# Two-layer decoder with modulation, attention, spatial gating, convolution and feed-forward

A Trainium2 kernel in raw Bass, and a series of changes to it. Each change is traced through the code, then its result is given.

SP streams weight units of four K tiles through the four `raw` slots, and the Scalar engine rounds each unit into `whi` while the Vector engine keeps the remainder in `wlo`. The Tensor engine multiplies both parts with the split activations in `h` or `act`, and each output tile goes out through `half` to `z`, `gu` or `xt`. Beside this work SP loads pieces of the modulation weights into the four `ada` slots. The Vector engine sums a group's eight pieces in `acc`, `reduce_ada` folds the 128 partitions with matmuls against `ones`, and `keep_mod` stores four columns of `mod`. Counting semaphores such as `lo_ready`, `ada_step`, `acc_ready`, `red_done`, `tile_done` and `tile_free` carry the order between the engines, and also within one engine.

## The inputs

The reference program's inputs, by name, type and shape:

~~~text
x: float32 [1, 256, 2048]
c: float32 [1, 2048]
positions: int32 [1, 256]
ada_w: float32 [2, 2048, 12288]
ada_b: float32 [2, 12288]
norm_mix: float32 [2, 2048]
norm_ffn: float32 [2, 2048]
ab_w_in: float32 [1, 2048, 5632]
sgu_w: float32 [1, 4, 128, 128]
sgu_b: float32 [1, 4, 128]
ab_w_out: float32 [1, 2048, 2048]
conv_w_in: float32 [1, 2048, 6144]
conv_w: float32 [1, 3, 2048]
conv_w_out: float32 [1, 2048, 2048]
ffn_w_gate: float32 [2, 2048, 5632]
ffn_w_up: float32 [2, 2048, 5632]
ffn_w_down: float32 [2, 5632, 2048]
final_norm: float32 [2048]
~~~

## The kernel

This version passes the check below. Parts that the changes do not touch are left out, as marked.

~~~python
from contextlib import ExitStack
import numpy as np
import concourse.bass as bass
from concourse import mybir
F32 = mybir.dt.float32
F32R = mybir.dt.float32r
I32 = mybir.dt.int32
ALU = mybir.AluOpType
ACT = mybir.ActivationFunctionType
AX_X = mybir.AxisListType.X
P = 128
D = 2048
S = 256
KT = D // P
HEADS = 12
GROUPS = 4
D_FF = 5632
MIX_TILES = 5632 // P
CHUNKS = D_FF // 512
SCALE = float(P) ** -0.5
EPS = 1e-6
ROPE_DIM = 32
ROPE_THETA = 500000.0
MASKED = -1e30
BRANCHES = ((128, 1), (512, 4), (2048, 16))
HALF_PI = float(np.pi / 2)
SIN_MAX = 3.1415925
TWO_PI_A = 6.28125
TWO_PI_B = round((2 * np.pi - TWO_PI_A) * 2**19) / 2**19
TWO_PI_C = 2 * np.pi - TWO_PI_A - TWO_PI_B
ROUND = 12582912.0
RAW = 4
PAIR = 2
BANKS = 8
COLS = 512
ADA_SLOTS = 4
PIECES = KT // 2
ADA_GROUPS = 6 * D // COLS
SH_M, SC_M, G_M, SH_F, SC_F, G_F = range(6)
# ... lines 40 to 45 left out
NORM_BANK = 7
ROPE_ORDER = [b + 6 * s for b in range(6) for s in range(2)]
def mod_column(layer, which, n):
    return 6 * KT * layer + KT * which + n
def decoder_kernel(nc, xT, c_col, pos, ada_w, ada_b, g_mix, g_ffn, w_in, sgu_w, sgu_b, w_out,
                   conv_in, conv_w, conv_out, ff_gate, ff_up, ff_down, g_fin, rope_const, ident_in,
                   mask_in, outT):
    with ExitStack() as ctx:
        def sb(name, shape, dt=F32):
            return ctx.enter_context(nc.sbuf_tensor(name, shape, dt))
        def sems(names):
            return [ctx.enter_context(nc.semaphore(n)) for n in names.split()]
        x = sb("x", [P, KT, S])
        h = sb("h", [P, KT, 2 * S], F32R)
        z = sb("z", [P, 48, S])
        raw = sb("raw", [P, RAW, 4, COLS])
        whi = [sb(f"whi{s}", [P, 4, COLS], F32R) for s in range(PAIR)]
        wlo = [sb(f"wlo{s}", [P, 4, COLS], F32R) for s in range(PAIR)]
        ada = sb("ada", [P, ADA_SLOTS, 2, COLS])
        acc = sb("acc", [P, 2, COLS])
        scratch = sb("scratch", [P, 2048])
        half = scratch[:, 0:1024].rearrange("p (s t) -> p s t", s=4)
        xt = scratch[:, 1024:2048].rearrange("p (s t) -> p s t", s=4)
        act = sb("act", [P, 4, 2 * S], F32R)
        gu = sb("gu", [P, 2, 2, S])
        rstd = sb("rstd", [P, S])
        mod = sb("mod", [P, 12 * KT])
        adab = sb("adab", [P, 12 * KT])
        gain = sb("gain", [P, 5, KT])
        gsc = sb("gsc", [P, KT])
        cact = sb("cact", [P, KT])
        cwt = sb("cwt", [P, 3, KT])
        eps = sb("eps", [P, 2])
        ones = sb("ones", [P, P])
        ident = sb("ident", [P, P])
        mask = sb("mask", [P, 3 * P])
        rc = sb("rc", [ROPE_DIM, 2 + ROPE_DIM])
        tables = sb("tables", [ROPE_DIM + 1, 2 * S])
# ... lines 84 to 99 left out
        ps = ctx.enter_context(nc.psum_tensor("ps", [P, BANKS, COLS], F32))
# ... lines 101 to 119 left out
        N_CONST = 9
        def rows(w):
            return w.rearrange("(t p) n -> p t n", p=P)
        def layer_rows(w):
            return w.rearrange("l (t p) n -> l p t n", p=P)
# ... lines 125 to 128 left out
        def _(sp):
            def load_unit(u, r, pieces, first=False):
                if not first:
                    sp.wait_ge(lo_ready, u - RAW + 1)
                for dst, src in pieces:
                    sp.dma_start(dst, src).then_inc(raw_loaded[r], 32 // len(pieces))
            def load_ada(j, layer, col, q0, q1, first=False):
                for q in range(q0, q1):
                    if not (first and q < ADA_SLOTS):
                        sp.wait_ge(ada_step, 2 * (PIECES * j + q - ADA_SLOTS + 1))
                    sp.dma_start(ada[:, q % ADA_SLOTS], ada_v[layer, :, 2 * q:2 * q + 2, bass.ds(col, COLS)])\
                        .then_inc(ada_loaded[q % ADA_SLOTS], 16)
            def load_group(u, w, col, j=None, layer=0, first=False):
                for k in range(4):
                    load_unit(u + k, k, [(raw[:, k], w[:, 4 * k:4 * k + 4, bass.ds(col, COLS)])], first)
                    if j is not None:
                        load_ada(j, layer, (j - ADA_GROUPS * layer) * COLS, 2 * k, 2 * k + 2)
            def load_chunk(u, layer, c, j=None):
                for n in range(8):
                    g, k = n // 4, n % 4
                    load_unit(u + n, k, [(raw[:, k, :, 256 * a:256 * a + 256],
                                          w[layer, :, 4 * k:4 * k + 4, bass.ds(512 * c + 256 * g, 256)])
                                         for a, w in enumerate((gate_v, up_v))])
                    if j is not None:
                        load_ada(j, 1, (j - ADA_GROUPS) * COLS, n, n + 1)
                for g in range(4):
                    load_unit(u + 8 + g, g, [(raw[:, g], down_v[layer, :, bass.ds(4 * c, 4), COLS * g:COLS * g + COLS])])
            sp.dma_start(cact[:, :], c_col).then_inc(c_loaded, 16)
            load_ada(0, 0, 0, 0, 2, first=True)
            sp.dma_start(x[:, :, :], xT.rearrange("(t p) s -> p t s", p=P)).then_inc(x_loaded, 16)
            load_ada(0, 0, 0, 2, PIECES, first=True)
            with sp.Fori(1, J_IN) as j:
                load_ada(j, 0, j * COLS, 0, PIECES)
            load_group(U_IN, w_in_v, 0, J_IN, first=True)
            with sp.Fori(0, 5) as i:
                for g in range(2):
                    load_group(U_IN + 4 + 8 * i + 4 * g, w_in_v, (2 * i + 1 + g) * COLS, J_IN + 1 + 2 * i + g)
            with sp.Fori(0, 2) as i:
                for g in range(2):
                    load_group(U_OUT + 8 * i + 4 * g, w_out_v, (2 * i + g) * COLS, J_OUT + 2 * i + g)
            with sp.Fori(0, CHUNKS) as c:
                load_chunk(U_F0 + 12 * c, 0, c, J_F0 + c)
            with sp.Fori(0, 4) as i:
                for g in range(2):
                    load_group(U_CI + 8 * i + 4 * g, conv_in_v, (2 * i + g) * COLS, J_CI + 2 * i + g, 1)
            with sp.Fori(0, 2) as i:
                load_group(U_CI2 + 8 * i, conv_in_v, (8 + 2 * i) * COLS, J_CI2 + i, 1)
                load_group(U_CI2 + 8 * i + 4, conv_in_v, (9 + 2 * i) * COLS)
            for g in range(4):
                load_group(U_CO + 4 * g, conv_out_v, g * COLS, J_CO + g if g < 3 else None, 1)
            with sp.Fori(0, CHUNKS) as c:
                load_chunk(U_F1 + 12 * c, 1, c)
            for n in range(4):
                sp.wait_ge(out_ready, 4 * n + 4)
                sp.dma_start(outT.rearrange("(t p) s -> p t s", p=P)[:, 4 * n:4 * n + 4, :],
                             z[:, 32 + 4 * n:36 + 4 * n, :]).then_inc(out_stored, 16)
            sp.wait_ge(out_stored, 64)
        @block.gpsimd
        def _(pool):
            def add_residual(T, n):
                pool.wait_ge(tile_free, BANKS + T + 1)
                nc.gpsimd.tensor_tensor(x[:, n, :], x[:, n, :], xt[:, n % 4, :], ALU.add).then_inc(x_done, 1)
            nc.gpsimd.memset(ones[:, :], 1.0).then_inc(pool_const, 1)
            nc.gpsimd.memset(eps[:, 0:1], EPS).then_inc(pool_const, 1)
            nc.gpsimd.memset(eps[:, 1:2], 0.0).then_inc(x_done, 4)
# ... lines 194 to 204 left out
            with pool.Fori(0, 2) as i:
                for n in range(8):
                    pool.wait_ge(tile_free, BANKS + T_OUT + 8 * i + n + 1)
                    xn = x[:, bass.ds(8 * i + n, 1), :]
                    nc.gpsimd.tensor_tensor(xn, xn, xt[:, n % 4:n % 4 + 1, :], ALU.add).then_inc(x_done, 1)
            with pool.Fori(0, CHUNKS) as c:
                for n in range(KT):
                    add_residual(T_F0 + 24 * c + 8 + n, n)
            with pool.Fori(0, 4) as i:
                for n in range(4):
                    pool.wait_ge(tile_free, BANKS + T_CI2 + 4 * i + n + 1)
                    hx = z[:, bass.ds(32 + 4 * i + n, 1), :]
                    nc.gpsimd.tensor_tensor(hx, z[:, bass.ds(16 + 4 * i + n, 1), :], hx, ALU.mult).then_inc(conv_prod, 1)
                for n in range(4):
                    pool.wait_ge(conv_sum, 4 * i + n + 1)
# ... lines 220 to 227 left out
        def _(sa):
            def round_unit(used, fills, r, s):
                if used is not None:
                    sa.wait_ge(unit_used, used)
                sa.wait_ge(raw_loaded[r], 32 * fills)
                nc.scalar.activation(whi[s][:, :, :], raw[:, r], ACT.Copy).then_inc(hi_ready, 1)
            def cross_out(T, n, scale=None):
                sa.wait_ge(tile_done, T + 1)
                sa.wait_ge(tile_free, T + 5)
                nc.scalar.activation(half[:, n % 4, :], ps[:, n % BANKS, S:2 * S],
                                     ACT.Copy if scale is None else ACT.Identity,
                                     scale=1.0 if scale is None else scale).then_inc(half_ready, 1)
            def group(used, fills, T, b, scale=None):
                for k in range(4):
                    if k == 3:
                        for n in range(4):
                            cross_out(T + n, b + n, None if scale is None else scale(n))
                    round_unit(used + k + 1 if k < 3 else None, fills + (k + 2) // RAW + 1, (k + 2) % RAW, k % PAIR)
            def chunk(used, fills, T, layer, F, last=False):
                for n in range(12):
                    if n in (3, 7):
                        g = n // 4
                        t, b = T + 4 * g, 4 + 4 * g
                        for m in range(3):
                            cross_out(t + m, b + m)
                        sa.wait_ge(tile_free, BANKS + t + 1)
                        nc.scalar.activation(gu[:, 0, 0, :], gu[:, 0, 0, :], ACT.Silu).then_inc(silu_ready, 1)
                        cross_out(t + 3, b + 3)
                        sa.wait_ge(tile_free, BANKS + t + 3)
                        nc.scalar.activation(gu[:, 1, 0, :], gu[:, 1, 0, :], ACT.Silu).then_inc(silu_ready, 1)
                    if n >= 8:
                        g = n - 8
                        for m in range(4):
                            col = mod_column(layer, G_F, 4 * g + m)
                            cross_out(T + 8 + 4 * g + m, 4 + 4 * g + m, mod[:, col:col + 1])
                    if not (last and n >= 10):
                        round_unit(used + 3 * (n // 4) + n % 4 + 1 if n < 8 and n % 4 < 3 else None,
                                   fills + (n + 2) // RAW + 1, (n + 2) % RAW, n % PAIR)
            def norm(k, X):
                if k:
                    sa.wait_ge(x_done, X)
                else:
                    sa.wait_ge(x_loaded, 16)
                nc.scalar.activation(z[:, 0:12, :], x[:, 0:12, :], ACT.Square).then_inc(sq_ready, 1)
                if k:
                    sa.wait_ge(x_done, X + 4)
                nc.scalar.activation(z[:, 12:16, :], x[:, 12:16, :], ACT.Square).then_inc(sq_ready, 1)
                sa.wait_ge(ms_ready, k + 1)
                nc.scalar.activation(rstd[:, :], ps[:, NORM_BANK, 0:S], ACT.Sqrt, bias=eps[:, 0:1], scale=1.0 / D)\
                    .then_inc(std_ready, 1)
            def norm_hi(k, base, layer, which):
                sa.wait_ge(mod_done, ADA_GROUPS * layer + 4 * which + 4)
                for n in range(KT):
                    sa.wait_ge(h_step, KT * k + n + 1)
                    col = mod_column(layer, which, n)
                    nc.scalar.activation(h[:, n, 0:S], xt[:, n % 4, :], ACT.Identity, bias=mod[:, col:col + 1])\
                        .then_inc(h_hi, 1)
# ... lines 285 to 306 left out
            for i in range(HEADS + 2):
                if i < HEADS:
                    sa.wait_ge(v_done, i + 1)
                    if i >= 2:
                        sa.wait_ge(o_done, i - 1)
                    nc.scalar.activation(vtok[:, i % 2, :], ps[:, 6 + i % 2, 0:S], ACT.Copy).then_inc(v_ready, 1)
                    sa.wait_ge(nmx_ready, i + 1)
                    for q, (a, b) in enumerate(((0, P), (P, 3 * P))):
                        nc.scalar.activation(prob[:, i % 2, a:b], prob[:, i % 2, a:b], ACT.Exp, bias=nmx[:, i, q:q + 1],
                                             accum_out=den[:, i, q:q + 1]).then_inc(e_done, 1)
                if 1 <= i <= HEADS:
                    a = i - 1
                    sa.wait_ge(pt_done, a + 1)
                    if a >= 2:
                        sa.wait_ge(o_done, a - 1)
                    nc.scalar.activation(probT[:, a % 2, :], ps[:, 2 + a % 2, 0:3 * P], ACT.Copy).then_inc(pt_ready, 1)
                if i >= 2:
                    a = i - 2
                    sa.wait_ge(o_done, a + 1)
                    nc.scalar.activation(h[:, a, 0:S], ps[:, 4 + a % 2, 0:S], ACT.Copy).then_inc(h_hi, 1)
            for n in range(3):
                sa.wait_ge(sgt_done, n + 1)
                nc.scalar.activation(wst if n == 2 else gflat[:, COLS * n:COLS * n + COLS], ps[:, n, :], ACT.Copy)\
                    .then_inc(sgt_ready, 1)
            sa.wait_ge(gated, GROUPS)
            nc.scalar.activation(h[:, HEADS:KT, 0:S], z[:, 36:40, :], ACT.Copy).then_inc(h_hi, GROUPS)
            sa.wait_ge(mod_done, 4 * G_M + 4)
            with sa.Fori(0, 2) as i:
                for g in range(2):
                    group(V_OUT + 3 * g + 6 * i, U_OUT // RAW + g + 2 * i, T_OUT + 4 * g + 8 * i, 4 + 4 * g,
                          lambda n: mod[:, bass.ds(mod_column(0, G_M, 4 * g + n) + 8 * i, 1)])
            norm(1, X_F0)
            norm_hi(1, H_N1, 0, SH_F)
            with sa.Fori(0, CHUNKS) as c:
                sa.wait_ge(mod_done, 4 * G_F + 4)
                chunk(V_F0 + 6 * c, U_F0 // RAW + 3 * c, T_F0 + 24 * c, 0, 4 * c)
            norm(2, X_CO)
            norm_hi(2, H_N2, 1, SH_M)
            with sa.Fori(0, 6) as i:
                for g in range(2):
                    group(V_CI + 3 * g + 6 * i, U_CI // RAW + g + 2 * i, T_CI + 4 * g + 8 * i, 4 + 4 * g)
            for n in range(4):
                sa.wait_ge(conv_out_ready, 4 * n + 4)
                nc.scalar.activation(h[:, 4 * n:4 * n + 4, 0:S], z[:, 4 * n:4 * n + 4, :], ACT.Copy).then_inc(h_hi, 4)
            sa.wait_ge(mod_done, ADA_GROUPS + 4 * G_M + 4)
            for g in range(4):
                group(V_CO + 3 * g, U_CO // RAW + g, T_CO + 4 * g, 4 + 4 * g,
                      lambda n: mod[:, mod_column(1, G_M, 4 * g + n):mod_column(1, G_M, 4 * g + n) + 1])
            norm(3, X_F1)
            norm_hi(3, H_N3, 1, SH_F)
            sa.wait_ge(mod_done, J_END)
            with sa.Fori(0, CHUNKS - 1) as c:
                chunk(V_F1 + 6 * c, U_F1 // RAW + 3 * c, T_F1 + 24 * c, 1, 4 * c)
            chunk(V_F1 + 6 * (CHUNKS - 1), (U_END - 12) // RAW, T_END - 24, 1, 4 * (CHUNKS - 1), last=True)
            norm(4, X_END)
        @block.vector
        def _(ve):
            def rest_unit(u, r, s):
                ve.wait_ge(hi_ready, u + 1)
                nc.vector.tensor_tensor(wlo[s][:, :, :], raw[:, r], whi[s][:, :, :].bitcast(F32), ALU.subtract)\
                    .then_inc(lo_ready, 1)
            def sum_ada(j, q0, q1):
                for q in range(q0, q1):
                    ve.wait_ge(ada_loaded[q % ADA_SLOTS], 16 * (2 * j + q // ADA_SLOTS + 1))
                    for e in range(2):
                        src, c = ada[:, q % ADA_SLOTS, e, :], cact[:, 2 * q + e:2 * q + e + 1]
                        if q == 0:
                            nc.vector.tensor_scalar(acc[:, e, :], src, c, None, ALU.mult).then_inc(ada_step, 1)
                        else:
                            ve.wait_ge(ada_step, 2 * PIECES * j + 2 * q + e - 1)
                            nc.vector.scalar_tensor_tensor(out=acc[:, e, :], in0=src, scalar=c, in1=acc[:, e, :],
                                                           op0=ALU.mult, op1=ALU.add).then_inc(ada_step, 1)
                if q1 == PIECES:
                    ve.wait_ge(ada_step, 2 * PIECES * (j + 1))
                    nc.vector.tensor_tensor(acc[:, 0, :], acc[:, 0, :], acc[:, 1, :], ALU.add).then_inc(acc_ready, 1)
            def keep_mod(j, b):
                ve.wait_ge(red_done, j + 1)
                nc.vector.tensor_tensor(mod[:, bass.ds(4 * j, 4)], ps[:, b % BANKS, 0:4], adab[:, bass.ds(4 * j, 4)],
                                        ALU.add).then_inc(mod_done, 1)
            def to_z(T, b, at):
                ve.wait_ge(half_ready, T + 1)
                nc.vector.tensor_tensor(z[:, bass.ds(at, 1), :], ps[:, b % BANKS:b % BANKS + 1, 0:S],
                                        half[:, b % 4:b % 4 + 1, :], ALU.add).then_inc(tile_free, 1)
            def to_x(T, b, X, scale):
                ve.wait_ge(half_ready, T + 1)
                ve.wait_ge(x_done, X + 1)
                nc.vector.scalar_tensor_tensor(out=xt[:, b % 4, :], in0=ps[:, b % BANKS, 0:S], scalar=scale,
                                               in1=half[:, b % 4, :], op0=ALU.mult, op1=ALU.add).then_inc(tile_free, 1)
            def group(u, T, b, out, j=None, kept=None):
                for k in range(4):
                    if k == 0 and kept is not None:
                        keep_mod(kept, b + 3)
                    if j is not None:
                        sum_ada(j, 2 * k, 2 * k + 2)
                    if k == 3:
                        for n in range(4):
                            out(T + n, b + n, n)
                    rest_unit(u + k + 2, (k + 2) % RAW, k % PAIR)
            def hidden(T, b, F, g):
                if g:
                    ve.wait_ge(act_ready, F)
                for m in range(4):
                    ve.wait_ge(half_ready, T + m + 1)
                    nc.vector.tensor_tensor(gu[:, m // 2, m % 2, :], ps[:, (b + m) % BANKS, 0:S], half[:, m, :],
                                            ALU.add).then_inc(tile_free, 1)
                ve.wait_ge(tile_free, BANKS + T + 4)
                for f in range(2):
# ... lines 414 to 418 left out
                for f in range(2):
                    ve.wait_ge(up_step, 2 * F + f + 3)
                    nc.vector.tensor_tensor(act[:, 2 * g + f, S:2 * S], gu[:, f, 1, :],
                                            act[:, 2 * g + f, 0:S].bitcast(F32), ALU.subtract).then_inc(act_ready, 1)
            def chunk(u, T, X, layer, F, j=None, kept=None, last=False):
                for n in range(12):
                    if n == 0 and kept is not None:
                        keep_mod(kept, 4 + 3)
                    if n < 8 and j is not None:
                        sum_ada(j, n, n + 1)
                    if n in (3, 7):
                        hidden(T + n - 3, 4 + n - 3, F + n // 4 * 2, n // 4)
                    if n >= 8:
                        for m in range(4):
                            o = 4 * (n - 8) + m
                            col = mod_column(layer, G_F, o)
                            to_x(T + 8 + o, 4 + o, X + o, mod[:, col:col + 1])
                    if not (last and n >= 10):
                        rest_unit(u + n + 2, (n + 2) % RAW, n % PAIR)
            def norm_scale(k):
                for q, (a, b) in enumerate(((0, 12), (12, 16))):
                    ve.wait_ge(sq_ready, 2 * k + q + 1)
                    nc.vector.tensor_reduce(ssq[:, q, :], z[:, a:b, :].rearrange("p n t -> p t n"), AX_X, ALU.add)\
                        .then_inc(ssq_ready, 1)
                ve.wait_ge(std_ready, k + 1)
                nc.vector.reciprocal(rstd[:, :], rstd[:, :]).then_inc(rstd_ready, 1)
            def norm(k, base, layer, sh, g):
                ve.wait_ge(mod_done, ADA_GROUPS * layer + 4 * (sh + 1) + 4)
                sc = mod_column(layer, sh + 1, 0)
                nc.vector.scalar_tensor_tensor(out=gsc[:, :], in0=mod[:, sc:sc + KT], scalar=1.0, in1=gain[:, g, :],
                                               op0=ALU.add, op1=ALU.mult).then_inc(gsc_ready, 1)
                if k:
                    norm_scale(k)
                ve.wait_ge(gsc_ready, k + 1)
                ve.wait_ge(rstd_ready, k + 1)
                for n in range(KT + 2):
                    if n < KT:
                        if n >= 4:
                            ve.wait_ge(h_ready, base + n - 3)
                        nc.vector.scalar_tensor_tensor(out=xt[:, n % 4, :], in0=x[:, n, :], scalar=gsc[:, n:n + 1],
                                                       in1=rstd[:, :], op0=ALU.mult, op1=ALU.mult).then_inc(h_step, 1)
                    if n >= 2:
                        m = n - 2
                        col = mod_column(layer, sh, m)
                        ve.wait_ge(h_hi, base + m + 1)
                        nc.vector.scalar_tensor_tensor(out=h[:, m, S:2 * S], in0=xt[:, m % 4, :],
                                                       scalar=mod[:, col:col + 1], in1=h[:, m, 0:S].bitcast(F32),
                                                       op0=ALU.add, op1=ALU.subtract).then_inc(h_ready, 1)
            nc.vector.memset(gu[:, :, :, :], 0.0).then_inc(tile_free, BANKS)
            ve.wait_ge(const_loaded, 16 * N_CONST)
            ve.wait_ge(pos_loaded, 16)
            steps = [0]
            def angle(ins):
                steps[0] += 1
                ins.then_inc(ang_step, 1)
                ve.wait_ge(ang_step, steps[0])
            angle(nc.vector.tensor_copy(ang, posi))
            angle(nc.vector.tensor_scalar(ang, ang, rc[:, 0:1], None, ALU.mult))
            angle(nc.vector.tensor_scalar(turns, ang, 1.0 / (2 * np.pi), ROUND, ALU.mult, ALU.add))
            angle(nc.vector.tensor_scalar(turns, turns, -ROUND, None, ALU.add))
            for part in (TWO_PI_A, TWO_PI_B, TWO_PI_C):
                angle(nc.vector.scalar_tensor_tensor(out=ang, in0=turns, scalar=-part, in1=ang,
                                                     op0=ALU.mult, op1=ALU.add))
            angle(nc.vector.tensor_scalar(angc, ang, HALF_PI, -2 * np.pi, ALU.is_gt, ALU.mult))
            angle(nc.vector.scalar_tensor_tensor(out=angc, in0=angc, scalar=HALF_PI, in1=ang, op0=ALU.add, op1=ALU.add))
            angle(nc.vector.tensor_scalar(ang, ang, SIN_MAX, -SIN_MAX, ALU.min, ALU.max))
            angle(nc.vector.tensor_scalar(angc, angc, SIN_MAX, -SIN_MAX, ALU.min, ALU.max))
            ve.wait_ge(cact_ready, 1)
            sum_ada(0, 0, PIECES)
            ve.wait_ge(sin_ready, 2)
            nc.vector.tensor_scalar(sinT, sinT, rc[:, 1:2], None, ALU.mult).then_inc(rope_ready, 1)
            norm_scale(0)
            with ve.Fori(1, J_IN) as j:
                keep_mod(j - 1, 3)
                sum_ada(j, 0, PIECES)
            rest_unit(0, 0, 0)
            rest_unit(1, 1, 1)
            norm(0, H_N0, 0, SH_M, 0)
            group(U_IN, T_IN, 0, lambda T, b, n: to_z(T, b, n), J_IN, J_IN - 1)
            with ve.Fori(0, 5) as i:
                for g in range(2):
                    group(U_IN + 4 + 4 * g + 8 * i, T_IN + 4 + 4 * g + 8 * i, 4 + 4 * g,
                          lambda T, b, n: to_z(T, b, T), J_IN + 1 + g + 2 * i, J_IN + g + 2 * i)
            def add_rotated(n):
                b = ROPE_ORDER[n]
                ve.wait_ge(cos_done, n + 1)
                ve.wait_ge(rot_used, n + 1)
                zz = z[0:ROPE_DIM, 2 * b:2 * b + 2, :].rearrange("p a t -> p (a t)")
                nc.vector.tensor_tensor(zz, zz, rot[:, n % 2, :], ALU.add).then_inc(rope_done, 1)
            ve.wait_ge(rope_ready, 1)
            for n in range(2 * 6):
# ... lines 510 to 519 left out
            for i in range(HEADS + 2):
                if i < HEADS:
# ... lines 522 to 524 left out
                    nc.vector.scalar_tensor_tensor(out=prob[:, i % 2, :], in0=ps[:, i % 2, 0:3 * P], scalar=SCALE,
                                                   in1=mask[:, :], op0=ALU.mult, op1=ALU.add).then_inc(sc_used, 1)
                    ve.wait_ge(sc_used, i + 1)
                    for q, (a, b) in enumerate(((0, P), (P, 3 * P))):
# ... lines 529 to 545 left out
            for g in range(GROUPS):
                ve.wait_ge(mixed_done, g + 1)
                nc.vector.tensor_tensor(z[:, 36 + g, :], z[:, 36 + g, :], ps[:, 4 + g, 0:S], ALU.mult).then_inc(gated, 1)
            ve.wait_ge(h_hi, H_MIX + KT)
            nc.vector.tensor_tensor(h[:, HEADS:KT, S:2 * S], z[:, 36:40, :], h[:, HEADS:KT, 0:S].bitcast(F32),
# ... lines 551 to 565 left out
            def taps(N, n0):
                def wt(tap, m):
                    return cwt[:, tap, bass.ds(n0 + m, 1)]
# ... lines 569 to 572 left out
                for d in (1, 2):
                    for m in range(4):
                        ve.wait_ge(conv_step, 2 * N + 4 * (d - 1) + m + 1)
                        nc.vector.scalar_tensor_tensor(
                            out=gu4[:, m:m + 1, d:S], in0=z[:, bass.ds(32 + n0 + m, 1), 0:S - d], scalar=wt(2 - d, m),
                            in1=gu4[:, m:m + 1, d:S], op0=ALU.mult, op1=ALU.add)\
                            .then_inc(conv_step if d == 1 else conv_sum, 1)
            with ve.Fori(0, 2) as i:
                for g in range(2):
# ... lines 582 to 595 left out
            with ve.Fori(0, CHUNKS - 1) as c:
                chunk(U_F1 + 12 * c, T_F1 + 24 * c, X_F1 + 16 * c, 1, 4 * CHUNKS + 4 * c)
            chunk(U_END - 12, T_END - 24, X_END - 16, 1, 8 * CHUNKS - 4, last=True)
            norm_scale(4)
            ve.wait_ge(rstd_ready, 5)
            for n in range(KT):
                nc.vector.scalar_tensor_tensor(out=z[:, 32 + n, :], in0=x[:, n, :], scalar=gain[:, 4, n:n + 1],
                                               in1=rstd[:, :], op0=ALU.mult, op1=ALU.mult).then_inc(out_ready, 1)
        @block.tensor
        def _(pe):
            def pair(b, s, k, col, rhs, start, stop):
                nc.tensor.matmul(ps[:, b, :], whi[s][:, k, col:col + P], rhs, start=start, stop=False)
                return nc.tensor.matmul(ps[:, b, 0:S], wlo[s][:, k, col:col + P], rhs[:, 0:S], start=False, stop=stop)
            def reduce_ada(j, b):
                pe.wait_ge(acc_ready, j + 1)
                for n in range(4):
                    last = nc.tensor.matmul(ps[:, b, n:n + 1], acc[:, 0, n * P:(n + 1) * P], ones[:, 0:1],
                                            start=True, stop=True)
                last.then_inc(red_done, 1)
            def group(u, T, b, ready=None, kept=None):
                for k in range(4):
                    pe.wait_ge(lo_ready, u + k + 1)
                    if k == 0:
                        if ready is not None:
                            pe.wait_ge(h_ready, ready + 1)
                        if kept is not None:
                            pe.wait_ge(tile_free, T + 4)
                            reduce_ada(kept, (b + 3) % BANKS)
                    for n in range(4):
                        if k == 0:
                            pe.wait_ge(tile_free, T + n + 1)
                            if n == 3 and kept is not None:
                                pe.wait_ge(mod_done, kept + 1)
                        for t in range(4):
                            if n == 0 and ready is not None:
                                pe.wait_ge(h_ready, ready + 4 * k + t + 1)
                            last = pair((b + n) % BANKS, k % PAIR, t, P * n, h[:, 4 * k + t, :],
                                        k == 0 and t == 0, k == 3 and t == 3)
                        if k == 3:
                            last.then_inc(tile_done, 1)
                    if k < 3:
                        last.then_inc(unit_used, 1)
            def chunk(u, T, ready, F, kept=None):
                for g in range(2):
                    b = 4 + 4 * g
                    for k in range(4):
                        pe.wait_ge(lo_ready, u + 4 * g + k + 1)
                        if k == 0 and g == 0:
                            pe.wait_ge(h_ready, ready + 1)
                            if kept is not None:
                                pe.wait_ge(tile_free, T + 4)
                                reduce_ada(kept, (b + 3) % BANKS)
                        for n in range(4):
                            if k == 0:
                                pe.wait_ge(tile_free, T + 4 * g + n + 1)
                                if n == 3 and g == 0 and kept is not None:
                                    pe.wait_ge(mod_done, kept + 1)
                            for t in range(4):
                                if n == 0 and g == 0:
                                    pe.wait_ge(h_ready, ready + 4 * k + t + 1)
                                last = pair((b + n) % BANKS, k % PAIR, t, P * (n // 2) + 256 * (n % 2),
                                            h[:, 4 * k + t, :], k == 0 and t == 0, k == 3 and t == 3)
                            if k == 3:
                                last.then_inc(tile_done, 1)
                        if k < 3:
                            last.then_inc(unit_used, 1)
                for g in range(4):
                    b = 4 + 4 * g
                    pe.wait_ge(lo_ready, u + 8 + g + 1)
                    order = [(n, t) for t in range(4) for n in range(4)] if g == 0 else \
                        [(n, t) for n in range(4) for t in range(4)]
                    for n, t in order:
                        if g == 0 and n == 0:
                            pe.wait_ge(act_ready, F + t + 1)
                        if t == 0:
                            pe.wait_ge(tile_free, T + 8 + 4 * g + n + 1)
                        last = pair((b + n) % BANKS, g % PAIR, t, P * n, act[:, t, :], t == 0, t == 3)
                        if t == 3:
                            last.then_inc(tile_done, 1)
            def norm(k, T):
                pe.wait_ge(ssq_ready, 2 * k + 2)
                pe.wait_ge(tile_free, T + 4)
                for q in range(2):
                    last = nc.tensor.matmul(ps[:, NORM_BANK, 0:S], ones[:, :], ssq[:, q, :], start=(q == 0), stop=(q == 1))
                last.then_inc(ms_ready, 1)
            pe.wait_ge(pool_const, 1)
            pe.wait_ge(tile_free, BANKS)
# ... lines 683 to 691 left out
            for n, b in enumerate(ROPE_ORDER):
                if n >= 2:
                    pe.wait_ge(rot_used, n - 1)
                nc.tensor.matmul(ps[0:ROPE_DIM, 4 + n % 2, :], rc[:, 2:2 + ROPE_DIM],
                                 z[0:ROPE_DIM, 2 * b:2 * b + 2, :].rearrange("p a t -> p (a t)"),
                                 start=True, stop=True).then_inc(rot_done, 1)
            for i in range(HEADS + 2):
                if i < HEADS:
                    if i >= 2:
                        pe.wait_ge(v_ready, i - 1)
                    for n in range(2):
                        last = nc.tensor.transpose(ps[:, 6 + i % 2, n * P:(n + 1) * P],
                                                   z[:, 24 + i, n * P:(n + 1) * P], ident[:, :])
                    last.then_inc(v_done, 1)
                    if i == 0:
                        pe.wait_ge(rope_done, 12)
# ... lines 708 to 712 left out
                if 1 <= i <= HEADS:
# ... lines 714 to 717 left out
                    for n in range(3):
                        last = nc.tensor.transpose(ps[:, 2 + k % 2, n * P:(n + 1) * P],
                                                   prob[:, k % 2, n * P:(n + 1) * P], ident[:, :])
                    last.then_inc(pt_done, 1)
                if i >= 2:
                    k = i - 2
# ... lines 724 to 729 left out
                    nc.tensor.matmul(ps[:, 4 + k % 2, P:S], vtok[:, k % 2, P:S], probT[:, k % 2, S:3 * P],
                                     start=False, stop=True).then_inc(o_done, 1)
            pe.wait_ge(gelu_ready, 1)
            pe.wait_ge(tril_ready, 1)
            pe.wait_ge(sc_used, HEADS)
            pe.wait_ge(pt_ready, HEADS)
            for n in range(3):
                for m in range(4):
                    g, half_t = 2 * n + m // 2, m % 2
                    src = wsr[:, m * P:(m + 1) * P] if n == 2 else z[:, 40 + g, half_t * P:(half_t + 1) * P]
                    last = nc.tensor.transpose(ps[:, n, m * P:(m + 1) * P], src, ident[:, :])
                last.then_inc(sgt_done, 1)
            pe.wait_ge(sgt_ready, 3)
            pe.wait_ge(v_ready, HEADS)
            pe.wait_ge(h_ready, H_MIX + HEADS)
            for g in range(GROUPS):
                for n in range(2):
                    nc.tensor.matmul(ps[:, 4 + g, n * P:(n + 1) * P], vgt[:, g, n * P:(n + 1) * P],
                                     wst[:, g * P:(g + 1) * P], start=True, stop=False)
                    last = nc.tensor.matmul(ps[:, 4 + g, n * P:(n + 1) * P], ones[ROPE_DIM:ROPE_DIM + 1, :],
                                            sgub[:, g * P:(g + 1) * P], start=False, stop=True)
                last.then_inc(mixed_done, 1)
            pe.wait_ge(gated, GROUPS)
            with pe.Fori(0, 2) as i:
# ... lines 754 to 773 left out
def mask_constant():
    dist = np.arange(S)[:, None] - np.arange(S)[None, :]
    count = sum((dist >= 0) & (dist % d == 0) & (dist // d <= w // d) for w, d in BRANCHES)
    m = np.where(count > 0, np.log(np.maximum(count, 1)), MASKED).astype(np.float32)
    return np.concatenate([m[:P, :P], m[P:]], axis=1)
def rope_constants():
    n = ROPE_DIM // 2
    freq = (np.float32(ROPE_THETA) ** (-np.arange(0, ROPE_DIM, 2, dtype=np.float32) / np.float32(ROPE_DIM)))
    swap = np.roll(np.eye(ROPE_DIM, dtype=np.float32), n, axis=1)
    sign = np.repeat(np.array([-1, 1], np.float32), n)
    return np.concatenate([np.tile(freq.astype(np.float32), 2)[:, None], sign[:, None], swap], axis=1)
def kernel(**inputs):
# ... lines 786 to 788 left out
    def columns(v):
        return np.moveaxis(v.reshape(*v.shape[:-1], -1, P), -1, 0)
# ... lines 791 to 802 left out
        "conv_in": a["conv_w_in"][0],
        "conv_w": columns(a["conv_w"][0]),
        "conv_out": a["conv_w_out"][0],
        "ff_gate": a["ffn_w_gate"],
        "ff_up": a["ffn_w_up"],
        "ff_down": a["ffn_w_down"],
        "g_fin": columns(a["final_norm"]),
        "rope_const": rope_constants(),
        "ident_in": np.eye(P, dtype=np.float32),
        "mask_in": mask_constant(),
    }
    arrays = {k: np.ascontiguousarray(v) for k, v in arrays.items()}
    nc = bacc.Bacc("TRN2", target_bir_lowering=False, num_devices=1)
    aps = {k: nc.dram_tensor(k, v.shape, mybir.dt.from_np(v.dtype), kind="ExternalInput").ap()
           for k, v in arrays.items()}
    outT = nc.dram_tensor("outT", (D, S), F32, kind="ExternalOutput").ap()
    decoder_kernel(nc, **aps, outT=outT)
    r = run_bass_kernel_spmd(nc, [arrays], core_ids=[0])
    return np.ascontiguousarray(r.results[0]["outT"].T)[None]
~~~

## The check

Each version is built for the chip and then run in the instruction-level simulator with its race detector on. The run must end, and the outputs must be finite and agree with the reference within bounds. A version can fail by a data race (a PSUM bank conflict among them), a semaphore race, a deadlock, NaN or inf, wrong values, a read of memory that it has not written, or a refusal by the build. The simulator fills memory that was never written with NaN and refuses most reads of bytes that still belong to an earlier tile.

## Change 1, to the kernel above

~~~diff
--- before.py
+++ after.py
@@ -62,7 +62,7 @@
         whi = [sb(f"whi{s}", [P, 4, COLS], F32R) for s in range(PAIR)]
         wlo = [sb(f"wlo{s}", [P, 4, COLS], F32R) for s in range(PAIR)]
         ada = sb("ada", [P, ADA_SLOTS, 2, COLS])
-        acc = sb("acc", [P, 2, COLS])
+        acc = sb("acc", [P, 3, COLS])
         scratch = sb("scratch", [P, 2048])
         half = scratch[:, 0:1024].rearrange("p (s t) -> p s t", s=4)
         xt = scratch[:, 1024:2048].rearrange("p (s t) -> p s t", s=4)
@@ -144,38 +144,42 @@
                     if j is not None:
                         load_ada(j, layer, (j - ADA_GROUPS * layer) * COLS, 2 * k, 2 * k + 2)
             def load_chunk(u, layer, c, j=None):
-                for n in range(8):
+                for n in range(12):
                     g, k = n // 4, n % 4
-                    load_unit(u + n, k, [(raw[:, k, :, 256 * a:256 * a + 256],
-                                          w[layer, :, 4 * k:4 * k + 4, bass.ds(512 * c + 256 * g, 256)])
-                                         for a, w in enumerate((gate_v, up_v))])
-                    if j is not None:
-                        load_ada(j, 1, (j - ADA_GROUPS) * COLS, n, n + 1)
-                for g in range(4):
-                    load_unit(u + 8 + g, g, [(raw[:, g], down_v[layer, :, bass.ds(4 * c, 4), COLS * g:COLS * g + COLS])])
+                    if n < 8:
+                        load_unit(u + n, k, [(raw[:, k, :, 256 * a:256 * a + 256],
+                                              w[layer, :, 4 * k:4 * k + 4, bass.ds(512 * c + 256 * g, 256)])
+                                             for a, w in enumerate((gate_v, up_v))])
+                    else:
+                        load_unit(u + n, k, [(raw[:, k], down_v[layer, :, bass.ds(4 * c, 4), COLS * k:COLS * k + COLS])])
+                    if j is not None and n >= 4:
+                        load_ada(j, 1, (j - ADA_GROUPS) * COLS, n - 4, n - 3)
             sp.dma_start(cact[:, :], c_col).then_inc(c_loaded, 16)
             load_ada(0, 0, 0, 0, 2, first=True)
             sp.dma_start(x[:, :, :], xT.rearrange("(t p) s -> p t s", p=P)).then_inc(x_loaded, 16)
             load_ada(0, 0, 0, 2, PIECES, first=True)
             with sp.Fori(1, J_IN) as j:
                 load_ada(j, 0, j * COLS, 0, PIECES)
-            load_group(U_IN, w_in_v, 0, J_IN, first=True)
+            load_group(U_IN, w_in_v, 0, first=True)
             with sp.Fori(0, 5) as i:
                 for g in range(2):
-                    load_group(U_IN + 4 + 8 * i + 4 * g, w_in_v, (2 * i + 1 + g) * COLS, J_IN + 1 + 2 * i + g)
-            with sp.Fori(0, 2) as i:
-                for g in range(2):
-                    load_group(U_OUT + 8 * i + 4 * g, w_out_v, (2 * i + g) * COLS, J_OUT + 2 * i + g)
+                    load_group(U_IN + 4 + 8 * i + 4 * g, w_in_v, (2 * i + 1 + g) * COLS, J_IN + 2 * i + g)
+            load_group(U_OUT, w_out_v, 0, J_OUT - 1)
+            for g in range(1, 4):
+                load_group(U_OUT + 4 * g, w_out_v, g * COLS, J_OUT + g - 1)
+            load_ada(J_F0 - 1, 0, (J_F0 - 1) * COLS, 0, PIECES)
             with sp.Fori(0, CHUNKS) as c:
                 load_chunk(U_F0 + 12 * c, 0, c, J_F0 + c)
+            load_group(U_CI, conv_in_v, 0)
             with sp.Fori(0, 4) as i:
                 for g in range(2):
-                    load_group(U_CI + 8 * i + 4 * g, conv_in_v, (2 * i + g) * COLS, J_CI + 2 * i + g, 1)
-            with sp.Fori(0, 2) as i:
-                load_group(U_CI2 + 8 * i, conv_in_v, (8 + 2 * i) * COLS, J_CI2 + i, 1)
-                load_group(U_CI2 + 8 * i + 4, conv_in_v, (9 + 2 * i) * COLS)
-            for g in range(4):
-                load_group(U_CO + 4 * g, conv_out_v, g * COLS, J_CO + g if g < 3 else None, 1)
+                    load_group(U_CI + 4 + 8 * i + 4 * g, conv_in_v, (2 * i + g + 1) * COLS, J_CI + 2 * i + g, 1)
+            load_group(U_CI + 36, conv_in_v, 9 * COLS, J_CI2, 1)
+            load_group(U_CI + 40, conv_in_v, 10 * COLS)
+            load_group(U_CI + 44, conv_in_v, 11 * COLS, J_CI2 + 1, 1)
+            load_group(U_CO, conv_out_v, 0)
+            for g in range(1, 4):
+                load_group(U_CO + 4 * g, conv_out_v, g * COLS, J_CO + g - 1, 1)
             with sp.Fori(0, CHUNKS) as c:
                 load_chunk(U_F1 + 12 * c, 1, c)
             for n in range(4):
@@ -378,7 +382,7 @@
                                                            op0=ALU.mult, op1=ALU.add).then_inc(ada_step, 1)
                 if q1 == PIECES:
                     ve.wait_ge(ada_step, 2 * PIECES * (j + 1))
-                    nc.vector.tensor_tensor(acc[:, 0, :], acc[:, 0, :], acc[:, 1, :], ALU.add).then_inc(acc_ready, 1)
+                    nc.vector.tensor_tensor(acc[:, 2, :], acc[:, 0, :], acc[:, 1, :], ALU.add).then_inc(acc_ready, 1)
             def keep_mod(j, b):
                 ve.wait_ge(red_done, j + 1)
                 nc.vector.tensor_tensor(mod[:, bass.ds(4 * j, 4)], ps[:, b % BANKS, 0:4], adab[:, bass.ds(4 * j, 4)],
@@ -489,8 +493,9 @@
             nc.vector.tensor_scalar(sinT, sinT, rc[:, 1:2], None, ALU.mult).then_inc(rope_ready, 1)
             norm_scale(0)
             with ve.Fori(1, J_IN) as j:
+                sum_ada(j, 0, 2)
                 keep_mod(j - 1, 3)
-                sum_ada(j, 0, PIECES)
+                sum_ada(j, 2, PIECES)
             rest_unit(0, 0, 0)
             rest_unit(1, 1, 1)
             norm(0, H_N0, 0, SH_M, 0)
@@ -609,7 +614,7 @@
             def reduce_ada(j, b):
                 pe.wait_ge(acc_ready, j + 1)
                 for n in range(4):
-                    last = nc.tensor.matmul(ps[:, b, n:n + 1], acc[:, 0, n * P:(n + 1) * P], ones[:, 0:1],
+                    last = nc.tensor.matmul(ps[:, b, n:n + 1], acc[:, 2, n * P:(n + 1) * P], ones[:, 0:1],
                                             start=True, stop=True)
                 last.then_inc(red_done, 1)
             def group(u, T, b, ready=None, kept=None):
@@ -812,7 +817,7 @@
         "mask_in": mask_constant(),
     }
     arrays = {k: np.ascontiguousarray(v) for k, v in arrays.items()}
-    nc = bacc.Bacc("TRN2", target_bir_lowering=False, num_devices=1)
+    nc = bacc.Bacc("TRN2", target_bir_lowering=False, num_devices=1, dynamic_dma_scratch_size=1024)
     aps = {k: nc.dram_tensor(k, v.shape, mybir.dt.from_np(v.dtype), kind="ExternalInput").ap()
            for k, v in arrays.items()}
     outT = nc.dram_tensor("outT", (D, S), F32, kind="ExternalOutput").ap()
~~~

The change adds a third row to `acc` for the finished sum that `reduce_ada` reads, starts each early `sum_ada` before `keep_mod`, issues `ada` loads later among the weight loads, and sets a DMA scratch size. Two things are to be checked: whether the next group's first writes to `acc` are ordered after the add reading those rows, and whether SP's `lo_ready` waits never depend on `ada` pieces queued behind them.

In `sum_ada` the pieces with `q == 0` overwrite `acc[:, 0, :]` and `acc[:, 1, :]`, and their only wait is on `ada_loaded`. The add that closes a group reads both rows and signals only `acc_ready`. In `ve.Fori(1, J_IN)`, trip 1 ends with the add of group 1, and trip 2 opens with `sum_ada(j, 0, 2)`, ahead of `keep_mod(j - 1, 3)` and its `red_done` wait. SP's load of that first piece waited for `ada_step` 2 * (16 + 0 - 4 + 1) = 26, and the add itself waited for 32. Both counts cover pieces and neither covers the add, so the write of `acc[:, 0, :]` has no order after the add's read. The Trainium skill's VectorE page draws an operation's last input as consumed before the next one issues, but says too that a next operation that is not held starts earlier; the check requires the wait.

SP's order holds. Where `load_group` queues them, pieces 2k and 2k + 1 follow unit u + 4 + k, whose `lo_ready` count comes from `rest_unit` of unit u + k, two passes before those pieces are summed. The fault is the data race on `acc`.

Verdict: it fails with a data race.

Result: the version failed with a data race.

~~~text
RaceCondition: Single-core race (core 0)
WRITE(acc) without proper synchronization with prior op READ(acc) which is DVE instruction #51, but this WRITE is only synchronized with DVE instructions through #50.
Prior Instruction I-3189 : DVE TensorTensor wait:S[ada_step]>=R[DVE_tmp_3186] out=[dt.float32@acc_set+1024:[[1536, 128], [1, 512]]] in=[dt.float32@acc_set:[[1536, 128], [1, 512]], dt.float32@acc_set+512:[[1536, 128], [1, 512]]] op=AluOpType.add  update:S[acc_ready]++1
[cut]
~~~

## Change 2, to the kernel above

~~~diff
--- before.py
+++ after.py
@@ -338,7 +338,6 @@
             norm(1, X_F0)
             norm_hi(1, H_N1, 0, SH_F)
             with sa.Fori(0, CHUNKS) as c:
-                sa.wait_ge(mod_done, 4 * G_F + 4)
                 chunk(V_F0 + 6 * c, U_F0 // RAW + 3 * c, T_F0 + 24 * c, 0, 4 * c)
             norm(2, X_CO)
             norm_hi(2, H_N2, 1, SH_M)
@@ -354,7 +353,6 @@
                       lambda n: mod[:, mod_column(1, G_M, 4 * g + n):mod_column(1, G_M, 4 * g + n) + 1])
             norm(3, X_F1)
             norm_hi(3, H_N3, 1, SH_F)
-            sa.wait_ge(mod_done, J_END)
             with sa.Fori(0, CHUNKS - 1) as c:
                 chunk(V_F1 + 6 * c, U_F1 // RAW + 3 * c, T_F1 + 24 * c, 1, 4 * c)
             chunk(V_F1 + 6 * (CHUNKS - 1), (U_END - 12) // RAW, T_END - 24, 1, 4 * (CHUNKS - 1), last=True)
@@ -365,9 +363,11 @@
                 ve.wait_ge(hi_ready, u + 1)
                 nc.vector.tensor_tensor(wlo[s][:, :, :], raw[:, r], whi[s][:, :, :].bitcast(F32), ALU.subtract)\
                     .then_inc(lo_ready, 1)
-            def sum_ada(j, q0, q1):
+            def sum_ada(j, q0, q1, first=False):
                 for q in range(q0, q1):
                     ve.wait_ge(ada_loaded[q % ADA_SLOTS], 16 * (2 * j + q // ADA_SLOTS + 1))
+                    if q == 0 and not first:
+                        ve.wait_ge(acc_ready, j)
                     for e in range(2):
                         src, c = ada[:, q % ADA_SLOTS, e, :], cact[:, 2 * q + e:2 * q + e + 1]
                         if q == 0:
~~~

The change removes the Scalar engine's `mod_done` waits in the first feed-forward loop and before the second, and makes `sum_ada` wait on `acc_ready` before a group's first piece, unless `first` is set. Two things are to be checked: whether every `mod` column that `cross_out` takes as a scale is written, by an enforced order, before it is read, and whether `acc_ready` can reach `j` at every `sum_ada` call.

Layer 0's `G_F` scales are `mod` columns 80 to 95, which `keep_mod` writes for groups 20 to 23, so a `mod_done` count of 24 covers them. In the kernel above the removed wait for 24 stood before chunk 0's first `round_unit` and was met, so those `keep_mod` calls need nothing from that chunk on the Scalar engine. The Vector engine's `rest_unit` for unit u + 2 does need that `round_unit`, so the calls stand ahead of it in a strict FIFO. Layer 1's Vector `chunk` calls pass no `kept`, so every `keep_mod` precedes them. `hidden` comes later; its `act_ready` gates the down matmuls, whose `tile_done` gates each scaled `cross_out`.

`acc_ready` rises once per group, by the add queued when `q1 == PIECES`: at k = 3 in `group`, at n = 7 in `chunk`. SP loads groups in rising order, and `16 * (2 * j + q // ADA_SLOTS + 1)` holds the Vector engine to it. Before piece 0 of group j, exactly j adds are queued. Group 0 asks for 0, so every wait is met.

Verdict: it passes the check.

Result: the version passed the check.

## Change 3, to the kernel above

~~~diff
--- before.py
+++ after.py
@@ -447,8 +447,7 @@
                 sc = mod_column(layer, sh + 1, 0)
                 nc.vector.scalar_tensor_tensor(out=gsc[:, :], in0=mod[:, sc:sc + KT], scalar=1.0, in1=gain[:, g, :],
                                                op0=ALU.add, op1=ALU.mult).then_inc(gsc_ready, 1)
-                if k:
-                    norm_scale(k)
+                norm_scale(k)
                 ve.wait_ge(gsc_ready, k + 1)
                 ve.wait_ge(rstd_ready, k + 1)
                 for n in range(KT + 2):
~~~

The change makes the Vector engine's `norm` call `norm_scale` for every `k`, zero included, while the earlier direct call `norm_scale(0)` stays. Two things are to be checked: whether `rstd` holds the reciprocal of the root, taken once, when each `norm` multiplies by it, and whether the counts of `ssq_ready` and `rstd_ready` still match the thresholds that later norms wait for.

The direct call `norm_scale(0)` stands before `ve.Fori(1, J_IN)`. It inverts in place the root that the Scalar engine stored in `rstd`, and raises `rstd_ready` to 1. `norm(0, H_N0, 0, SH_M, 0)` now repeats it. `sq_ready` 1 and 2 and `std_ready` 1 are already met, so a second reciprocal is issued, which turns `rstd` back into the root and raises `rstd_ready` to 2. The later `ve.wait_ge(rstd_ready, k + 1)` asks for 1, a count the first reciprocal gave. `gsc_ready` covers only the earlier `gsc` instruction. The first `scalar_tensor_tensor` of the loop therefore reads `rstd` with no wait on the second write. The Trainium skill's VectorE page says program order does not make such a same-engine read safe.

The counts slip too. `ssq_ready` stands at 4 after norm 0, so `pe.wait_ge(ssq_ready, 2 * k + 2)` for k = 1 is met before norm 1's reductions. That fault and the wrong factor show only later; the race on `rstd` is met at norm 0's first read.

Verdict: it fails with a data race.

Result: the version failed with a data race.

~~~text
RaceCondition: Single-core race (core 0)
READ(rstd) without proper synchronization with prior op WRITE(rstd) which is DVE instruction #183, but this READ is only synchronized with DVE instructions through #180.
Prior Instruction I-3447 : DVE Reciprocal wait:S[std_ready]>=1 out=[dt.float32@rstd_set:[[256, 128], [1, 256]]] in=[dt.float32@rstd_set:[[256, 128], [1, 256]]]  update:S[rstd_ready]++1
[cut]
~~~

## Change 4, on top of change 2

~~~diff
--- before.py
+++ after.py
@@ -62,7 +62,7 @@
         whi = [sb(f"whi{s}", [P, 4, COLS], F32R) for s in range(PAIR)]
         wlo = [sb(f"wlo{s}", [P, 4, COLS], F32R) for s in range(PAIR)]
         ada = sb("ada", [P, ADA_SLOTS, 2, COLS])
-        acc = sb("acc", [P, 2, COLS])
+        acc = sb("acc", [P, 3, COLS])
         scratch = sb("scratch", [P, 2048])
         half = scratch[:, 0:1024].rearrange("p (s t) -> p s t", s=4)
         xt = scratch[:, 1024:2048].rearrange("p (s t) -> p s t", s=4)
@@ -144,15 +144,16 @@
                     if j is not None:
                         load_ada(j, layer, (j - ADA_GROUPS * layer) * COLS, 2 * k, 2 * k + 2)
             def load_chunk(u, layer, c, j=None):
-                for n in range(8):
+                for n in range(12):
                     g, k = n // 4, n % 4
-                    load_unit(u + n, k, [(raw[:, k, :, 256 * a:256 * a + 256],
-                                          w[layer, :, 4 * k:4 * k + 4, bass.ds(512 * c + 256 * g, 256)])
-                                         for a, w in enumerate((gate_v, up_v))])
-                    if j is not None:
-                        load_ada(j, 1, (j - ADA_GROUPS) * COLS, n, n + 1)
-                for g in range(4):
-                    load_unit(u + 8 + g, g, [(raw[:, g], down_v[layer, :, bass.ds(4 * c, 4), COLS * g:COLS * g + COLS])])
+                    if n < 8:
+                        load_unit(u + n, k, [(raw[:, k, :, 256 * a:256 * a + 256],
+                                              w[layer, :, 4 * k:4 * k + 4, bass.ds(512 * c + 256 * g, 256)])
+                                             for a, w in enumerate((gate_v, up_v))])
+                    else:
+                        load_unit(u + n, k, [(raw[:, k], down_v[layer, :, bass.ds(4 * c, 4), COLS * k:COLS * k + COLS])])
+                    if j is not None and n >= 4:
+                        load_ada(j, 1, (j - ADA_GROUPS) * COLS, n - 4, n - 3)
             sp.dma_start(cact[:, :], c_col).then_inc(c_loaded, 16)
             load_ada(0, 0, 0, 0, 2, first=True)
             sp.dma_start(x[:, :, :], xT.rearrange("(t p) s -> p t s", p=P)).then_inc(x_loaded, 16)
@@ -338,6 +339,7 @@
             norm(1, X_F0)
             norm_hi(1, H_N1, 0, SH_F)
             with sa.Fori(0, CHUNKS) as c:
+                sa.wait_ge(mod_done, 4 * G_F + 4)
                 chunk(V_F0 + 6 * c, U_F0 // RAW + 3 * c, T_F0 + 24 * c, 0, 4 * c)
             norm(2, X_CO)
             norm_hi(2, H_N2, 1, SH_M)
@@ -353,6 +355,7 @@
                       lambda n: mod[:, mod_column(1, G_M, 4 * g + n):mod_column(1, G_M, 4 * g + n) + 1])
             norm(3, X_F1)
             norm_hi(3, H_N3, 1, SH_F)
+            sa.wait_ge(mod_done, J_END)
             with sa.Fori(0, CHUNKS - 1) as c:
                 chunk(V_F1 + 6 * c, U_F1 // RAW + 3 * c, T_F1 + 24 * c, 1, 4 * c)
             chunk(V_F1 + 6 * (CHUNKS - 1), (U_END - 12) // RAW, T_END - 24, 1, 4 * (CHUNKS - 1), last=True)
@@ -378,7 +381,7 @@
                                                            op0=ALU.mult, op1=ALU.add).then_inc(ada_step, 1)
                 if q1 == PIECES:
                     ve.wait_ge(ada_step, 2 * PIECES * (j + 1))
-                    nc.vector.tensor_tensor(acc[:, 0, :], acc[:, 0, :], acc[:, 1, :], ALU.add).then_inc(acc_ready, 1)
+                    nc.vector.tensor_tensor(acc[:, 2, :], acc[:, 0, :], acc[:, 1, :], ALU.add).then_inc(acc_ready, 1)
             def keep_mod(j, b):
                 ve.wait_ge(red_done, j + 1)
                 nc.vector.tensor_tensor(mod[:, bass.ds(4 * j, 4)], ps[:, b % BANKS, 0:4], adab[:, bass.ds(4 * j, 4)],
@@ -484,13 +487,14 @@
             angle(nc.vector.tensor_scalar(ang, ang, SIN_MAX, -SIN_MAX, ALU.min, ALU.max))
             angle(nc.vector.tensor_scalar(angc, angc, SIN_MAX, -SIN_MAX, ALU.min, ALU.max))
             ve.wait_ge(cact_ready, 1)
-            sum_ada(0, 0, PIECES)
+            sum_ada(0, 0, PIECES, first=True)
             ve.wait_ge(sin_ready, 2)
             nc.vector.tensor_scalar(sinT, sinT, rc[:, 1:2], None, ALU.mult).then_inc(rope_ready, 1)
             norm_scale(0)
             with ve.Fori(1, J_IN) as j:
+                sum_ada(j, 0, 2)
                 keep_mod(j - 1, 3)
-                sum_ada(j, 0, PIECES)
+                sum_ada(j, 2, PIECES)
             rest_unit(0, 0, 0)
             rest_unit(1, 1, 1)
             norm(0, H_N0, 0, SH_M, 0)
@@ -609,7 +613,7 @@
             def reduce_ada(j, b):
                 pe.wait_ge(acc_ready, j + 1)
                 for n in range(4):
-                    last = nc.tensor.matmul(ps[:, b, n:n + 1], acc[:, 0, n * P:(n + 1) * P], ones[:, 0:1],
+                    last = nc.tensor.matmul(ps[:, b, n:n + 1], acc[:, 2, n * P:(n + 1) * P], ones[:, 0:1],
                                             start=True, stop=True)
                 last.then_inc(red_done, 1)
             def group(u, T, b, ready=None, kept=None):
@@ -812,7 +816,7 @@
         "mask_in": mask_constant(),
     }
     arrays = {k: np.ascontiguousarray(v) for k, v in arrays.items()}
-    nc = bacc.Bacc("TRN2", target_bir_lowering=False, num_devices=1)
+    nc = bacc.Bacc("TRN2", target_bir_lowering=False, num_devices=1, dynamic_dma_scratch_size=1024)
     aps = {k: nc.dram_tensor(k, v.shape, mybir.dt.from_np(v.dtype), kind="ExternalInput").ap()
            for k, v in arrays.items()}
     outT = nc.dram_tensor("outT", (D, S), F32, kind="ExternalOutput").ap()
~~~

The change puts the finished sum in a third `acc` row, starts early sums before `keep_mod`, moves `load_chunk`'s `ada` loads four units later, restores two `mod_done` waits and sets a DMA scratch size. Two things are to be checked: whether each `acc` row is rewritten only after its last reader has finished, and whether every `ada` piece can arrive without SP waiting on a `lo_ready` count that needs it.

The last reader of rows 0 and 1 is the add into `acc[:, 2, :]`. For group j - 1 it raises `acc_ready` to j, and piece 0 of group j waits `ve.wait_ge(acc_ready, j)` before it overwrites them; group 0 has no predecessor and takes `first=True`. Row 2 is read by the four matmuls of `reduce_ada`, which complete in order, and the last raises `red_done`. In the loop `keep_mod(j - 1, 3)` waits for `red_done` j ahead of `sum_ada(j, 2, PIECES)`, which holds the next add. `group` and `chunk` call `keep_mod` before any piece. Each row is free when rewritten.

`load_chunk` queues piece m behind unit u + m + 4, which waits for `lo_ready` u + m + 1. `rest_unit` for unit u + m gives it on pass m - 2, or in the preceding chunk or group for m below 2. The slot wait needs piece m - 4, also earlier. Piece m is summed on pass m, so no circle forms. The scratch, 16 KiB on the Trainium skill's SBUF page, shrinks to 1024, which makes room for the row's 2,048 bytes.

Verdict: it passes the check.

Result: the version passed the check.

## Change 5, on top of change 4

~~~diff
--- before.py
+++ after.py
@@ -160,23 +160,26 @@
             load_ada(0, 0, 0, 2, PIECES, first=True)
             with sp.Fori(1, J_IN) as j:
                 load_ada(j, 0, j * COLS, 0, PIECES)
-            load_group(U_IN, w_in_v, 0, J_IN, first=True)
+            load_group(U_IN, w_in_v, 0, first=True)
             with sp.Fori(0, 5) as i:
                 for g in range(2):
-                    load_group(U_IN + 4 + 8 * i + 4 * g, w_in_v, (2 * i + 1 + g) * COLS, J_IN + 1 + 2 * i + g)
-            with sp.Fori(0, 2) as i:
-                for g in range(2):
-                    load_group(U_OUT + 8 * i + 4 * g, w_out_v, (2 * i + g) * COLS, J_OUT + 2 * i + g)
+                    load_group(U_IN + 4 + 8 * i + 4 * g, w_in_v, (2 * i + 1 + g) * COLS, J_IN + 2 * i + g)
+            load_group(U_OUT, w_out_v, 0, J_OUT - 1)
+            for g in range(1, 4):
+                load_group(U_OUT + 4 * g, w_out_v, g * COLS, J_OUT + g - 1)
+            load_ada(J_F0 - 1, 0, (J_F0 - 1) * COLS, 0, PIECES)
             with sp.Fori(0, CHUNKS) as c:
                 load_chunk(U_F0 + 12 * c, 0, c, J_F0 + c)
+            load_group(U_CI, conv_in_v, 0)
             with sp.Fori(0, 4) as i:
                 for g in range(2):
-                    load_group(U_CI + 8 * i + 4 * g, conv_in_v, (2 * i + g) * COLS, J_CI + 2 * i + g, 1)
-            with sp.Fori(0, 2) as i:
-                load_group(U_CI2 + 8 * i, conv_in_v, (8 + 2 * i) * COLS, J_CI2 + i, 1)
-                load_group(U_CI2 + 8 * i + 4, conv_in_v, (9 + 2 * i) * COLS)
-            for g in range(4):
-                load_group(U_CO + 4 * g, conv_out_v, g * COLS, J_CO + g if g < 3 else None, 1)
+                    load_group(U_CI + 4 + 8 * i + 4 * g, conv_in_v, (2 * i + g + 1) * COLS, J_CI + 2 * i + g, 1)
+            load_group(U_CI + 36, conv_in_v, 9 * COLS, J_CI2, 1)
+            load_group(U_CI + 40, conv_in_v, 10 * COLS)
+            load_group(U_CI + 44, conv_in_v, 11 * COLS, J_CI2 + 1, 1)
+            load_group(U_CO, conv_out_v, 0)
+            for g in range(1, 4):
+                load_group(U_CO + 4 * g, conv_out_v, g * COLS, J_CO + g - 1, 1)
             with sp.Fori(0, CHUNKS) as c:
                 load_chunk(U_F1 + 12 * c, 1, c)
             for n in range(4):
@@ -613,7 +616,7 @@
             def reduce_ada(j, b):
                 pe.wait_ge(acc_ready, j + 1)
                 for n in range(4):
-                    last = nc.tensor.matmul(ps[:, b, n:n + 1], acc[:, 2, n * P:(n + 1) * P], ones[:, 0:1],
+                    last = nc.tensor.matmul(ps[:, b, n:n + 1], acc[:, 0, n * P:(n + 1) * P], ones[:, 0:1],
                                             start=True, stop=True)
                 last.then_inc(red_done, 1)
             def group(u, T, b, ready=None, kept=None):
~~~

The change issues the `ada` loads of the projection groups one weight group later, and makes `reduce_ada` take its stationary operand from `acc[:, 0]` instead of `acc[:, 2]`. Two things are to be checked: whether the row that `reduce_ada` reads holds the complete sum and stays unwritten during the matmuls, and whether SP's new order delivers each `ada` piece before a `lo_ready` wait that depends on it.

The add in `sum_ada` writes `acc[:, 2, :]`, while row 0 keeps only the products of the even K tiles, 8 of 16. `reduce_ada` now reads `acc[:, 0, n * P:(n + 1) * P]`. Group 0's add raises `acc_ready` to 1, and that one count releases two engines. On the Tensor engine `pe.wait_ge(acc_ready, j + 1)` lets the four matmuls of group 0 start. On the Vector engine, trip j = 1, `ve.wait_ge(acc_ready, j)` lets piece 0 of group 1 overwrite `acc[:, 0, :]`. The wait for those matmuls, on `red_done` in `keep_mod(j - 1, 3)`, stands after `sum_ada(j, 0, 2)`. The `std_ready` wait in `norm_scale(0)` comes through `ms_ready`, which the norm's matmuls raise and not those of `reduce_ada`, and from trip 2 on there is no such wait at all. The write is unordered against the matmuls' read, which is a data race. The half sum is a second fault, but it shows only when outputs are compared.

SP's order holds: where `load_group` queues them, pieces 2k and 2k + 1 follow unit u + 4 + k, whose `lo_ready` count comes from `rest_unit` of unit u + k, queued two passes before the Vector engine takes them.

Verdict: it fails with a data race.

Result: the version failed with a data race.

~~~text
RaceCondition: Single-core race (core 0)
WRITE(acc) without proper synchronization with prior op READ(acc) which is PE instruction #3, but this WRITE is only synchronized with PE instructions through #2.
Prior Instruction I-6193 :  PE Matmult wait:S[acc_ready]>=R[PE_tmp_6190] out=[dt.float32@ps_set+1536:[[4096, 128], [1, 1]]] in=[dt.float32@ones_set:[[128, 128], [1, 1]], dt.float32@acc_set:[[1536, 128], [1, 128]]] start_tensor_calc=True stop_tensor_calc=True tile_size=(128, 128) tile_position=(0, 0) 
[cut]
~~~
